# A change to a kernel

A Trainium2 kernel in Tile. Each change is traced through the code before it is run; then its result is given, and at the end why.

## The inputs

From the reference program:

~~~python
D_MODEL = 1024
BATCH = 1
SEQ = 512
DEPTH = 2
N_A = DEPTH // 2
N_B = DEPTH - N_A
EPS = 1e-6
D_FF = ((8 * D_MODEL + 3 * 256 - 1) // (3 * 256)) * 256
SSM_EXPAND = 2
D_INNER = SSM_EXPAND * D_MODEL
SSM_HEADDIM = 64
SSM_HEADS = D_INNER // SSM_HEADDIM
SSM_STATE = 128
SSM_GROUPS = 4
SSM_HPG = SSM_HEADS // SSM_GROUPS
CONV_W = 4
SSD_CHUNK = 256
D_XBC = D_INNER + 2 * SSM_GROUPS * SSM_STATE
D_SSM_IN = D_INNER + D_XBC + SSM_HEADS
NSA_HEADS = 16
NSA_KV_HEADS = 4
NSA_GROUP = NSA_HEADS // NSA_KV_HEADS
NSA_HEAD_DIM = 64
CMP_BLOCK = 32
CMP_STRIDE = 16
CMP_HIDDEN = 256
SEL_BLOCK = 64
N_SEL = 16
WINDOW = 512
Q_BLOCK = 128
N_BRANCH = 3
D_NSA_Q = NSA_HEADS * NSA_HEAD_DIM + NSA_HEADS * N_BRANCH
D_KV = 6 * NSA_KV_HEADS * NSA_HEAD_DIM
ROPE_THETA = 500000.0
ROT_DIMS = NSA_HEAD_DIM // 4
DEPTH_2 = 1
CHUNK = 64
GDN_HEADS = 4
GDN_HEAD_DIM = 128
GDN_WIDTH = GDN_HEADS * GDN_HEAD_DIM
GDN_CONV = 4
SB_HEADS = 8
SB_HEAD_DIM = 64
SB_WIDTH = SB_HEADS * SB_HEAD_DIM
def setup_inputs(seed=0):
    out = dict(first_inputs(seed))
    for name, value in second_inputs(seed + 1).items():
        if name != "x":
            out[name + "_2"] = value
    return out
def setup_inputs(seed=0):
    import zlib
    import numpy as np
    out = dict(_drawn_inputs(seed))
    spreads = {}
    factors = {'cmp_pos_k': 6.69,
     'norm_mix_pre_2': 4.022,
     'gdn_norm_w_2': 59.022,
     'norm_mix_post_2': 19.195,
     'norm_ffn_pre_2': 54.252,
     'norm_ffn_post_2': 103.796}
    for name, (base, spread) in spreads.items():
        noise = np.random.default_rng([zlib.crc32(name.encode()), seed]).standard_normal(out[name].shape)
        drawn = base * np.exp(spread * noise) if base else spread * noise
        out[name] = __import__('jax').numpy.asarray(drawn.astype(out[name].dtype))
    for name, factor in factors.items():
        out[name] = (out[name] * factor).astype(out[name].dtype)
    return out
~~~

## The kernel

This version passes the check below. Parts that the changes do not touch are left out, as marked.

~~~python
import math
from contextlib import ExitStack
from itertools import chain, islice
import numpy as np
import concourse.bass as bass
import concourse.tile as tile
from concourse import mybir
F32 = mybir.dt.float32
FR = mybir.dt.float32r
I32 = mybir.dt.int32
AF = mybir.ActivationFunctionType
ALU = mybir.AluOpType
AX = mybir.AxisListType
PSUM = bass.MemoryType.PSUM
NEG = -1.0e30
# ... lines 16 to 28 left out
def layout(i):
# ... lines 30 to 98 left out
    cm = np.where(16 * np.arange(32)[None, :] + 31 <= t[:, None], 0.0, NEG).astype(np.float32)
# ... lines 100 to 102 left out
    gm = [np.where(q < r, NEG, 0.0), np.where(q >= r, -NEG, 0.0), np.eye(64)[p % 64]]
# ... lines 104 to 111 left out
    d["k_sb"] = np.stack([p[:, None] > p[None, :], p[None, :] > p[:, None],
                          np.where(p[None, :] <= p[:, None], NEG, 0.0)], axis=1).astype(np.float32)
    d["k_qs"] = np.where(np.arange(32) < 2, 128.0 ** -0.5, 1.0).astype(np.float32)[:, None]
    d["k_ident"] = np.eye(128, dtype=np.float32)
    d["k_mask"] = np.where(p[None, :] < p[:, None], NEG, 0.0).astype(np.float32)
    d["k_sel"] = np.concatenate([np.eye(32)] * 2).astype(np.float32)
    return d
class Kern:
    def __init__(self, ctx, tc, A):
# ... lines 121 to 158 left out
        nc.scalar.activation(out=ct[:, 0], in_=self.cs, func=AF.Tanh, scale=0.5)
# ... lines 160 to 169 left out
    def touch(self, t):
        c = t[(slice(None),) + (0,) * (len(t.shape) - 2) + (slice(0, 1),)]
        if t.dtype == FR:
            self.nc.vector.tensor_tensor(out=c, in0=self.ones[:, 0:1], in1=self.ones[:, 0:1], op=ALU.subtract)
# ... lines 174 to 195 left out
    def wload(self, src, n=1024, eng=None):
# ... lines 197 to 200 left out
        (eng or nc.vector).tensor_tensor(out=t[:, 1, 0:n], in0=raw, in1=t[:, 0, 0:n], op=ALU.subtract)
        self.tick()
        return t
    def split(self, h, l, src):
        self.nc.scalar.activation(out=h, in_=src, func=AF.Copy)
        self.nc.vector.tensor_tensor(out=l, in0=src, in1=h, op=ALU.subtract)
# ... lines 207 to 211 left out
    def rsqrt(self, out, ss, mult, alloc=None):
# ... lines 213 to 231 left out
    def dot(self, w, out):
        self.nc.vector.scalar_tensor_tensor(out=w, in0=w, scalar=1.0, in1=self.cs, op0=ALU.mult, op1=ALU.mult,
                                            accum_out=out)
# ... lines 235 to 243 left out
    def shift_scale(self, sh_src, sc_src, bsh, bsc, norm, name):
        nc = self.nc
        T = self.const.tile([128, 8], F32, name="T" + name)
        G = self.const.tile([128, 8], F32, name="G" + name)
# ... lines 248 to 253 left out
    def start(self, weights):
# ... lines 255 to 259 left out
        G = self.const.tile([128, 8], F32, name="Gm0")
        T = self.const.tile([128, 8], F32, name="Tm0")
        tiles, done = [], []
        for kt in range(8):
# ... lines 264 to 277 left out
            nc.scalar.activation(out=v, in_=ps, func=AF.Identity, scale=G[:, k], bias=T[:, k])
# ... lines 279 to 327 left out
    def neg_rstd(self, src, mult, k):
# ... lines 329 to 332 left out
        for h in range(2):
            nc.scalar.activation(out=self.junk[k], in_=src[:, 512 * h:512 * h + 512], func=AF.Square,
                                 scale=math.sqrt(mult * big), accum_out=ss[:, h:h + 1])
# ... lines 336 to 343 left out
    def norm_T(self, i, sets):
        nc = self.nc
        tk = slice(128 * i, 128 * i + 128)
        for q in range(2):
# ... lines 348 to 352 left out
            for G, T, hT in sets:
                v = self.t2.tile([128, 4, 128], F32, name="v", tag="t2")
                for k in range(4):
                    kt = 4 * q + k
                    if T is None:
                        nc.scalar.activation(out=v[:, k], in_=ps[:, k], func=AF.Copy, scale=G[:, kt:kt + 1])
                    else:
                        nc.scalar.activation(out=v[:, k], in_=ps[:, k], func=AF.Identity,
                                             scale=G[:, kt:kt + 1], bias=T[:, kt:kt + 1])
# ... lines 362 to 444 left out
    def mamba(self, hT, first, gc, after):
        nc, A, tc = self.nc, self.A, self.tc
        with ExitStack() as es:
# ... lines 448 to 462 left out
            nc.scalar.activation(out=ea, in_=ea, func=AF.Exp)
# ... lines 464 to 472 left out
            nc.scalar.activation(out=e, in_=pd, func=AF.Abs, bias=hp[:, 0:1])
            nc.scalar.activation(out=e, in_=e, func=AF.Exp, scale=-1.0)
# ... lines 475 to 478 left out
            def decays():
# ... lines 480 to 492 left out
                nc.vector.tensor_tensor(out=acsR[32:64], in0=acs, in1=acsR[0:32], op=ALU.subtract)
# ... lines 494 to 507 left out
                nc.scalar.activation(out=tdt, in_=tdt, func=AF.Exp)
                nc.vector.tensor_tensor(out=tdt, in0=tdt, in1=dtok[:, 0:2], op=ALU.mult)
            nx = [0]
            def conv(ps, f, out):
# ... lines 512 to 515 left out
                nc.scalar.activation(out=acc, in_=ps, func=AF.Identity, scale=cw[:, f, 3:4], bias=cb_[:, f:f + 1])
# ... lines 517 to 529 left out
            def tiles(g, ts):
# ... lines 531 to 533 left out
                for t in ts:
# ... lines 535 to 546 left out
                    else:
                        th = self.t2.tile([128, 512], F32, name="cth", tag="t2")
                        nc.scalar.activation(out=th, in_=ps, func=AF.Tanh, scale=0.5)
# ... lines 550 to 552 left out
            def ssd(g):
# ... lines 554 to 595 left out
                def decayed(j):
                    M = []
                    for q in range(2):
# ... lines 599 to 607 left out
                        for c in range(2):
                            nc.scalar.activation(out=mb[:, c, 1], in_=pb[:, 256 * c + 128:256 * c + 256], func=AF.Exp,
                                                 bias=ntok[:, 2 * c, h:h + 1])
                        ce = two.tile([128, 256], F32, name="ce", tag="ce")
                        nc.scalar.activation(out=ce, in_=pb[:, 256:512], func=AF.Exp)
                        nc.scalar.activation(out=mb[:, :, 0::2], in_=mb[:, :, 0::2], func=AF.Exp)
# ... lines 614 to 621 left out
                for j in range(4):
# ... lines 623 to 625 left out
                    py = self.psC.tile([128, 512], F32, name="py", tag="c")
                    vs = [slice(128 * j + 64 * q, 128 * j + 64 * q + 64) for q in range(2)]
                    for c in range(2):
                        o = 256 * c
                        for q in range(2):
                            nc.tensor.matmul(py[64 * q:64 * q + 64, o:o + 256], lhsT=xdt[:, 2 * c, vs[q]],
                                             rhs=M[q][0][:, c, 0:256], start=True, stop=False)
                        for q in range(2):
                            nc.tensor.matmul(py[64 * q:64 * q + 64, o + 128:o + 256], lhsT=xdt[:, 2 * c + 1, vs[q]],
                                             rhs=M[q][0][:, c, 256:384], start=False, stop=(c == 0))
                    for q in range(2):
                        nc.tensor.matmul(py[64 * q:64 * q + 64, 256:512], lhsT=st[:, vs[q]], rhs=M[q][1],
                                         start=False, stop=True)
                    f = 4 * g + j
                    yv = two.tile([128, 512], F32, name="yv", tag="yv")
                    nc.vector.scalar_tensor_tensor(out=yv, in0=xs[j], scalar=dcol[:, f:f + 1], in1=py,
                                                   op0=ALU.mult, op1=ALU.add)
                    nc.vector.tensor_tensor(out=zs[j], in0=yv, in1=zs[j], op=ALU.mult)
                    if sqs is None:
                        sqs = one.tile([128, 512], F32, name="sqs", tag="sqs")
                        nc.scalar.activation(out=sqs, in_=zs[j], func=AF.Square)
                    else:
                        sq = two.tile([128, 512], F32, name="sq", tag="yv")
                        nc.scalar.activation(out=sq, in_=zs[j], func=AF.Square)
                        nc.vector.tensor_tensor(out=sqs, in0=sq, in1=sqs, op=ALU.add)
                    gh, gl = gT[j // 2][:, 0, j % 2], gT[j // 2][:, 1, j % 2]
                    nc.scalar.activation(out=gh, in_=zs[j], func=AF.Copy, scale=ncol[:, f:f + 1])
                    nc.vector.scalar_tensor_tensor(out=gl, in0=zs[j], scalar=ncol[:, f:f + 1],
                                                   in1=gh, op0=ALU.mult, op1=ALU.subtract)
                    if j < 3:
                        yield
                ps = self.psB.tile([128, 512], F32, name="px", tag="at")
                for i in range(4):
                    nc.tensor.matmul(ps[:, i:i + 1], lhsT=sqs[:, 128 * i:128 * i + 128], rhs=self.ones[:, 0:1],
                                     start=True, stop=True)
                rg = self.sm.tile([128, 4], F32, name="rg", tag="rg")
                self.rsqrt(rg, ps[:, 0:4], 0.25 / 512)
                nc.vector.tensor_scalar(out=rg, in0=rg, scalar1=0.5, scalar2=None, op0=ALU.mult)
                done[g] = gT, rg
                yield
            def output(g):
                gT, rg = done.pop(g)
                ws = [self.wload(A["ssm_out"][4 * g + j]) for j in range(4)]
                gp = None
                if g == 3:
                    self.load_x()
                    self.flush()
                    gp = self.rows(gc)
                yield from self.out_steps(gT, ws, 4, self.sink(ysum, g == 0, g == 3,
                                                               lambda i: (self.post(i, ysum[i], gp), after(i)),
                                                               rstd=rg))
            PAT = ((2, 1, 1, 1, 1, 2), (2, 3, 2, 2, 2, 2), (2, 3, 2, 2, 2, 2), (2, 3, 1, 1, 1, 0))
            for _ in tiles(0, range(6)):
                pass
            for g in range(4):
                dense = chain(output(g - 1) if g else (), tiles(g, range(6, 10)), tiles(g + 1, range(6)) if g < 3 else ())
                for n, _ in zip(PAT[g], ssd(g)):
                    for _ in islice(dense, n):
                        pass
                for _ in dense:
                    pass
            for _ in output(3):
                pass
    def proj_tok(self, hT, srcs, evac):
        ws = [self.wload(s, eng=self.nc.gpsimd) for s in srcs]
        for i in range(4):
            tk = slice(128 * i, 128 * i + 128)
            ps = self.psA.tile([128, 512], F32, name="ptok", tag="mm")[:, 0:256]
            for kt in range(8):
                h, w = hT[kt // 2][:, :, i, kt % 2], ws[kt // 4]
                a = slice((kt % 4) * 256, (kt % 4) * 256 + 256)
                self.mm3(ps, h[:, 0], h[:, 1], w[:, 0, a], w[:, 1, a], kt == 0, kt == 7)
            evac(i, ps)
    def spill_x(self):
        self.xd = self.dp.tile([512, 1024], F32, name="xd", tag="xd")
        for i in range(4):
            self.nc.sync.dma_start(out=self.xd[128 * i:128 * i + 128], in_=self.x[i])
    def nsa(self, hkv, query_input, gc, after):
        nc, A, tc = self.nc, self.A, self.tc
        with ExitStack() as es:
            P = lambda name, bufs: es.enter_context(tc.tile_pool(name=name, bufs=bufs))
            one, two, three, pp, pq = P("n1", 1), P("n2", 2), P("n3", 2), P("npp", 2), P("npt", 3)
            mrow = one.tile([128, 512], F32, name="mrow")
# ... lines 709 to 715 stand in the diff
            cmR = one.tile([128, 4, 32], FR, name="cmR")
            tmp = self.t2.tile([128, 512], F32, name="cmt", tag="t2")
            nc.sync.dma_start(out=tmp[:, 0:128], in_=A["k_cmask"].rearrange("p a b -> p (a b)"))
            nc.scalar.activation(out=cmR, in_=tmp[:, 0:128], func=AF.Copy)
            kcT = one.tile([128, 4, 2, 32], F32, name="kcT")
            vcr = one.tile([128, 4, 64], F32, name="vcr")
            vbd = one.tile([128, 4, 64], F32, name="vbd")
            nc.gpsimd.memset(kcT, 0.0)
            nc.gpsimd.memset(vcr, 0.0)
            nc.gpsimd.memset(vbd, 0.0)
            t2xs = []
            for z in range(2):
                t2x = self.s8.tile([128, 4, 512], F32, name="kc2", tag="s8")
                t2xs.append(t2x)
                nc.vector.memset(t2x[64:128, :, 511:512], 0.0)
                for m, ps in enumerate(self.proj_halves(hkv, [(A["w_kvT"][2 * z + m], 128) for m in range(2)])):
                    for e in range(2):
                        r = slice(64 * e, 64 * e + 64)
                        nc.scalar.activation(out=t2x[0:64, 2 * m + e], in_=ps[r], func=AF.Copy)
                        nc.vector.tensor_copy(t2x[64:128, 2 * m + e, 0:511], ps[r, 1:512])
            for z, nm in enumerate("kv"):
                t2x = t2xs[z]
                pe = two.tile([128, 16], F32, name="pe", tag="pe")
                w2 = self.t2.tile([128, 2, 64], F32, name="w2", tag="t2")
                nc.sync.dma_start(out=pe, in_=A["pe_" + nm])
                nc.sync.dma_start(out=w2, in_=A["w2_" + nm])
                ph = [self.psB.tile([128, 512], F32, name=f"ph{m}", tag="at") for m in range(2)]
                pa = self.t2.tile([128, 256], F32, name="pa", tag="t2")
                for j in range(16):
                    if j % 4 == 0:
                        w1 = self.raw(A["w1_" + nm][j // 4])
                    wj = w1[:, 256 * (j % 4):256 * (j % 4) + 256]
                    for m in range(2):
                        nc.tensor.matmul(ph[m][:, 0:124], lhsT=wj[:, 128 * m:128 * m + 128],
                                         rhs=t2x[:, :, 2 * j:2 * j + 481:16], start=(j == 0), stop=(j == 15))
                    if j == 0:
                        nc.vector.tensor_scalar(out=pa, in0=wj, scalar1=pe[:, 0:1], scalar2=None, op0=ALU.mult)
                    else:
                        nc.vector.scalar_tensor_tensor(out=pa, in0=wj, scalar=pe[:, j:j + 1], in1=pa,
                                                       op0=ALU.mult, op1=ALU.add)
                hid = self.t2.tile([128, 2, 124], F32, name="hid", tag="t2")
                pb = self.psB.tile([128, 512], F32, name="pbias", tag="at")
                for m in range(2):
                    nc.tensor.matmul(pb[:, m:m + 1], lhsT=pa[:, 128 * m:128 * m + 128], rhs=self.ones[:, 0:1],
                                     start=True, stop=True)
                bias = two.tile([128, 2], F32, name="bias", tag="bias")
                nc.vector.tensor_copy(bias, pb[:, 0:2])
                for m in range(2):
                    u = self.t2.tile([128, 124], F32, name="u", tag="t2")
                    th = self.t2.tile([128, 124], F32, name="th", tag="t2")
                    nc.vector.tensor_scalar(out=u, in0=ph[m][:, 0:124], scalar1=bias[:, m:m + 1], scalar2=0.5,
                                            op0=ALU.add, op1=ALU.mult)
                    nc.scalar.activation(out=th, in_=u, func=AF.Tanh)
                    nc.vector.scalar_tensor_tensor(out=hid[:, m], in0=th, scalar=1.0, in1=u,
                                                   op0=ALU.add, op1=ALU.mult)
                pc = self.psB.tile([128, 512], F32, name="pc", tag="at")
                if z == 0:
                    for m in range(2):
                        nc.tensor.matmul(pc[0:64, 0:124], lhsT=w2[:, m], rhs=hid[:, m], start=(m == 0), stop=(m == 1))
                    v = pc[0:64, 0:124].rearrange("p (h n) -> p h n", h=4)
                    nc.scalar.activation(out=kcT[0:64, :, 0, 0:31], in_=v, func=AF.Copy)
                    nc.vector.tensor_copy(kcT[64:128, :, 1, 0:31], v)
                else:
                    for g in range(4):
                        for m in range(2):
                            nc.tensor.matmul(pc[0:31, 64 * g:64 * g + 64], lhsT=hid[:, m, 31 * g:31 * g + 31],
                                             rhs=w2[:, m], start=(m == 0), stop=(m == 1))
                    for r in range(4):
                        nc.vector.tensor_copy(vcr[32 * r:32 * r + 31], pc[0:31, 0:256])
            hq = query_input()
            def rot(t):
                x1, x2 = t[:, :, :, 0:8], t[:, :, :, 8:16]
                cs, sn = [rope[:, k].unsqueeze(2).to_broadcast([128, 4, 4, 8]) for k in range(2)]
                tb = self.t2.tile([128, 4, 4, 4, 8], F32, name="rt", tag="t2")
                tt = [tb[:, k] for k in range(4)]
                for o, a, b in ((0, x1, cs), (1, x2, sn), (2, x2, cs), (3, x1, sn)):
                    nc.vector.tensor_tensor(out=tt[o], in0=a, in1=b, op=ALU.mult)
                nc.vector.tensor_tensor(out=x1, in0=tt[0], in1=tt[1], op=ALU.subtract)
                nc.vector.tensor_tensor(out=x2, in0=tt[2], in1=tt[3], op=ALU.add)
            def transp(dst, src, i, pool):
# ... lines 796 to 801 left out
            for b in range(2):
# ... lines 803 to 807 left out
                for i in range(4):
# ... lines 809 to 811 left out
                    nc.vector.tensor_tensor(out=sl, in0=src, in1=sh, op=ALU.subtract)
# ... lines 813 to 819 left out
            pg = self.psA.tile([128, 512], F32, name="pg", tag="mm")[0:48]
            self.proj_T(hq, w, pg, 48)
            gt = self.t2.tile([128, 512], F32, name="gt", tag="t2")[0:48]
            nc.scalar.activation(out=gt, in_=pg, func=AF.Tanh, scale=0.5)
            ps = self.psA.tile([128, 4, 128], F32, name="pgt", tag="mm")
            for i in range(4):
                nc.tensor.transpose(ps[:, i, 0:48], gt[:, 128 * i:128 * i + 128], self.ident[0:48, 0:48])
            gate = one.tile([128, 4, 48], F32, name="gate")
            nc.vector.tensor_scalar(out=gate, in0=ps[:, :, 0:48], scalar1=1.0, scalar2=0.5, op0=ALU.add, op1=ALU.mult)
            def cmp_p(g, qu):
                pss = self.psA.tile([128, 4, 4, 32], F32, name="psc", tag="mm")
                nc.tensor.matmul(pss, lhsT=self.identR, rhs=cmR.unsqueeze(2).to_broadcast([128, 4, 4, 32]),
                                 start=True, stop=False)
                for i in range(4):
                    for p in range(2):
                        nc.tensor.matmul(pss[:, i, 2 * p:2 * p + 2], lhsT=qu[p][:, 128 * i:128 * i + 128],
                                         rhs=kcT[:, g], start=False, stop=(i == 3 and p == 1))
                sm = lambda nm: self.sm.tile([128, 16], F32, name=nm, tag=nm)
                mx, sc = sm("cmx"), sm("csc")
                m4 = mx.rearrange("p (i j) -> p i j", i=4)
                nc.vector.tensor_reduce(out=m4, in_=pss[:, :, :, 0:31], axis=AX.X, op=ALU.max)
                nc.vector.tensor_scalar(out=mx, in0=mx, scalar1=-1.0e29, scalar2=None, op0=ALU.max)
                pc = self.t2.tile([128, 16, 32], F32, name="pcm", tag="t2")
                nc.gpsimd.memset(pc, 0.0)
                p3 = pc[:, :, 0:31]
                nc.vector.tensor_tensor(out=pc.rearrange("p (i j) n -> p i j n", i=4)[:, :, :, 0:31],
                                        in0=pss[:, :, :, 0:31],
                                        in1=m4.unsqueeze(3).to_broadcast([128, 4, 4, 31]), op=ALU.subtract)
                nc.scalar.activation(out=p3, in_=p3, func=AF.Exp)
                nc.vector.tensor_reduce(out=sc, in_=p3, axis=AX.X, op=ALU.add)
                nc.vector.tensor_scalar(out=sc, in0=sc, scalar1=1.0e-30, scalar2=None, op0=ALU.max)
                nc.vector.reciprocal(sc, sc)
                gv = gate.rearrange("p i (h b) -> p i h b", b=3)[:, :, 4 * g:4 * g + 4]
                nc.vector.tensor_tensor(out=sc.rearrange("p (i j) -> p i j", i=4),
                                        in0=sc.rearrange("p (i j) -> p i j", i=4), in1=gv[:, :, :, 0], op=ALU.mult)
                nc.vector.tensor_tensor(out=p3, in0=p3, in1=sc.unsqueeze(2).to_broadcast([128, 16, 31]), op=ALU.mult)
                ps = self.psA.tile([128, 512], F32, name="pct", tag="mm")
                for i in range(4):
                    nc.tensor.transpose(ps[:, 128 * i:128 * i + 128],
                                        pc[:, 4 * i:4 * i + 4].rearrange("p j n -> p (j n)"), self.ident)
                pcT = three.tile([128, 512], F32, name="pcT", tag="pcT")
                nc.scalar.activation(out=pcT, in_=ps, func=AF.Copy)
                return pcT
            def load_q(g):
                qt = one.tile([128, 4, 4, 64], F32, name="qtok", tag="ktok")
                self.proj_tok(hq, [A["w_q"][2 * g + j] for j in range(2)],
                              lambda i, ps: nc.scalar.activation(out=qt[:, i], in_=ps, func=AF.Copy, scale=0.125))
                qu = [self.t2.tile([128, 512], F32, name="qu", tag="t2") for p in range(2)]
                for p in range(2):
                    ps = self.psA.tile([128, 512], F32, name="pqu", tag="mm")
                    for i in range(4):
                        nc.tensor.transpose(ps[:, 128 * i:128 * i + 128],
                                            qt[:, i, 2 * p:2 * p + 2].rearrange("p h d -> p (h d)"), self.ident)
                    nc.vector.tensor_copy(qu[p], ps)
                rot(qt)
                qs = self.s8.tile([128, 4, 512], FR, name="qs", tag="s8")
                for i in range(4):
                    t = self.t2.tile([128, 4, 128], FR, name="qhl", tag="t2")
                    nc.scalar.activation(out=t[:, :, 0:64], in_=qt[:, i], func=AF.Copy)
                    nc.vector.tensor_tensor(out=t[:, :, 64:128], in0=qt[:, i], in1=t[:, :, 0:64], op=ALU.subtract)
                    transp(qs, t, i, (self.psA, "mm") if g else (self.psC, "c"))
                return cmp_p(g, qu), qs
            RO, BANKS = (0, 512, 128, 768), ((3,), (0, 2), (1,))
            KO = (0, 512, 896, 1152)
            def attend(g, pcT, qs):
                gv = gate.rearrange("p i (h b) -> p b i h", b=3)[:, :, :, 4 * g:4 * g + 4]
                oT = self.s8.tile([128, 2, 2, 512], FR, name="oT", tag="s8")
                for r in range(4):
                    nc.gpsimd.tensor_copy(vbd[32 * r:32 * r + 32, r], vcr[32 * r:32 * r + 32, g])
                def scores(j, b):
                    pr = pp.tile([128, 1280], F32, name="pr", tag="pr")
                    mx, su = [self.sm.tile([128, 4], F32, name=nm, tag=nm) for nm in ("amx", "asu")]
                    for rows in BANKS:
                        ps = self.psB.tile([128, 512], F32, name="pss", tag="at")
                        for i in rows:
                            n, o = 128 * i + 128, RO[i] - RO[rows[0]]
                            ls = qs[:, j, 128 * i:128 * i + 128]
                            for z in range(2):
                                nc.tensor.matmul(ps[:, o:o + n], lhsT=ls, rhs=kT[b][z][:, g, 0:n],
                                                 start=(z == 0), stop=(z == 1))
# ... lines 900 to 908 stand in the diff
                                                 op0=ALU.mult, op1=ALU.mult)
                    return pr
                def turn(pr):
                    pT = pq.tile([128, 1280], F32, name="pT", tag="pT")
                    for kts in ((0,), (1,), (2, 3)):
                        ps = self.psC.tile([128, 512], F32, name="ppt", tag="c")
                        k0 = KO[kts[0]]
                        for kt in kts:
                            for i in range(kt, 4):
                                c, r = KO[kt] - k0 + 128 * (i - kt), RO[i] + 128 * kt
                                nc.tensor.transpose(ps[:, c:c + 128], pr[:, r:r + 128], self.ident)
                        w = sum(512 - 128 * kt for kt in kts)
                        nc.scalar.activation(out=pT[:, k0:k0 + w], in_=ps[:, 0:w], func=AF.Copy)
                    return pT
                def values(p, b, pTs, po):
                    if b == 0:
                        nc.tensor.matmul(po, lhsT=vbd[:, 2 * p:2 * p + 2].rearrange("p e d -> p (e d)"), rhs=pcT,
                                         start=True, stop=False)
                    for kt in range(4):
                        for e in range(2):
                            nc.tensor.matmul(po[64 * e:64 * e + 64, 128 * kt:512],
                                             lhsT=V[b][:, kt, 64 * g:64 * g + 64], rhs=pTs[e][:, KO[kt]:KO[kt] + 512 - 128 * kt],
                                             start=False, stop=(b == 1 and kt == 3))
                    if b == 1:
                        self.split(oT[:, 0, p], oT[:, 1, p], po)
                todo = [(p, b, e) for p in range(2) for b in range(2) for e in range(2)]
                prs, pTs, pos = [], [], []
                for n in range(len(todo) + 2):
                    if n < len(todo):
                        p, b, e = todo[n]
                        prs.append(scores(2 * p + e, b))
                    if 0 < n <= len(todo):
                        pTs.append(turn(prs[n - 1]))
                    if n >= 3 and n % 2:
                        p, b, _ = todo[n - 3]
                        if b == 0:
                            pos.append(self.psD.tile([128, 512], F32, name="po", tag="o"))
                        values(p, b, pTs[n - 3:n - 1], pos[-1])
                return oT
            ysum = None
            qn = [load_q(0)]
            oTs = []
            for g in range(4):
                oTs.append(attend(g, *qn[g]))
                for n in ((1, 2), (3,), (), ())[g]:
                    qn.append(load_q(n))
                if g % 2:
                    if ysum is None:
                        ysum = self.new_y()
                    ws = [self.wload(A["w_o"][4 * (g // 2) + k]) for k in range(4)]
                    if g == 3:
                        self.load_x(self.xd)
                        self.flush()
                        gp = self.rows(gc)
                    self.out_chunk(oTs, ws, 4, self.sink(ysum, g == 1, g == 3,
                                                         lambda i: (self.post(i, ysum[i], gp), after(i))))
                    oTs = []
    def selector(self, pool, name="sel"):
        sel = pool.tile([64, 32], FR, name=name)
        t = self.t2.tile([128, 512], F32, name="seltmp", tag="t2")
        self.nc.sync.dma_start(out=t[0:64, 0:32], in_=self.A["k_sel"])
        self.nc.scalar.activation(out=sel, in_=t[0:64, 0:32], func=AF.Copy)
        return sel
    def rows_hl(self, out, src):
        self.nc.scalar.activation(out=out[0:32], in_=src, func=AF.Copy)
        self.nc.vector.tensor_tensor(out=out[32:64], in0=src, in1=out[0:32], op=ALU.subtract)
    def mix2(self, hT, gc, after):
        nc, A, tc = self.nc, self.A, self.tc
        with ExitStack() as outer:
            self.psum(3, 2)
            ya = self.gdn_sc(hT)
            self.psum(2, 2, 1)
            yb = self.stick(hT)
            self.psum(5)
            pool = outer.enter_context(tc.tile_pool(name="mg", bufs=1))
            tp = outer.enter_context(tc.tile_pool(name="mt", bufs=3))
            ys = (ya[0], yb, ya[1])
            mT = [pool.tile([128, 2, 2, 512], FR, name=f"mT{k}") for k in range(4)]
            for mp in range(4):
                wb = [self.wload(A["w_br"][b, mp]) for b in range(3)]
                for z in range(2):
                    m = 2 * mp + z
                    acc = tp.tile([128, 512], F32, name="macc", tag="macc")
                    for b in range(3):
# ... lines 993 to 996 left out
                        nc.scalar.activation(out=th, in_=pg, func=AF.Tanh, scale=0.5)
# ... lines 998 to 1015 left out
    def gdn_sc(self, hT):
        nc, A, tc = self.nc, self.A, self.tc
        with ExitStack() as es:
# ... lines 1019 to 1023 left out
            for o in (0, 128):
                nc.scalar.activation(out=sel2[:, :, o:o + 64], in_=sel2[:, :, o:o + 64], func=AF.Copy, scale=0.0)
# ... lines 1026 to 1041 left out
            nc.scalar.activation(out=ea, in_=ea, func=AF.Exp)
# ... lines 1043 to 1055 left out
            nc.scalar.activation(out=e, in_=pd[0:32], func=AF.Abs, bias=hp[:, 0:1])
            nc.scalar.activation(out=e, in_=e, func=AF.Exp, scale=-1.0)
            nc.vector.tensor_scalar(out=rl, in0=pd[0:32], scalar1=hp[:, 0:1], scalar2=0.0, op0=ALU.add, op1=ALU.max)
            nc.scalar.activation(out=row[32:64], in_=pd[32:64], func=AF.Tanh, scale=0.5)
# ... lines 1060 to 1065 left out
            def decays():
# ... lines 1067 to 1075 left out
                nc.scalar.activation(out=row[64:96], in_=g, func=AF.Exp)
                g3 = g.rearrange("p (c t) -> p c t", t=64)
                d3 = T2("gd").rearrange("p (c t) -> p c t", t=64)
                nc.vector.tensor_tensor(out=d3, in0=g3[:, :, 63:64].to_broadcast([32, 8, 64]), in1=g3, op=ALU.subtract)
                nc.scalar.activation(out=row[96:128], in_=d3.rearrange("p c t -> p (c t)"), func=AF.Exp)
# ... lines 1081 to 1099 left out
            def project(pr):
                H = heads[pr]
                ssq = self.psC.tile([128, 512], F32, name="ssq", tag="c")[0:32]
                for n in range(6):
# ... lines 1104 to 1118 left out
                    nc.scalar.activation(out=acc, in_=ps, func=AF.Copy, scale=cw[:, t, 3:4])
# ... lines 1120 to 1129 left out
                for e in range(2):
# ... lines 1131 to 1134 left out
                    nc.scalar.activation(out=th, in_=ps, func=AF.Tanh, scale=0.5)
# ... lines 1136 to 1148 left out
            def short(j):
# ... lines 1150 to 1163 left out
                nc.scalar.activation(out=acc, in_=xq[:, 3:515], func=AF.Copy, scale=sw[:, j, 2:3])
# ... lines 1165 to 1189 left out
    def gdn_pair(self, pr, H, W, y, one, two, three, R, sel, sel2, km, kb, kmR, col, beg, glast, gR, eR, nw):
# ... lines 1191 to 1203 left out
        for z in range(2):
# ... lines 1205 to 1212 left out
            nc.vector.tensor_tensor(out=t, in0=ps, in1=bc(0), op=ALU.subtract)
            nc.scalar.activation(out=t, in_=t, func=AF.Exp, scale=1.0 - 2.0 * z)
# ... lines 1215 to 1234 left out
        for lv in range(6):
# ... lines 1236 to 1240 left out
            if lv == 0:
# ... lines 1242 to 1244 left out
                nc.vector.tensor_tensor(out=flat(X), in0=idt, in1=t, op=ALU.subtract)
                pt = bank("pet")
                each(pt, E, None)
                nc.vector.tensor_tensor(out=flat(XT), in0=idt, in1=flat(pt), op=ALU.subtract)
# ... lines 1249 to 1255 left out
            if lv < 5:
# ... lines 1257 to 1259 left out
                nc.vector.tensor_tensor(out=XT, in0=XT, in1=pt, op=ALU.subtract)
                nc.vector.tensor_tensor(out=X, in0=X, in1=px, op=ALU.subtract)
                wide(Xb, X)
            else:
                for p in range(2):
                    nc.vector.tensor_tensor(out=Xb[par(p), :, :, p], in0=XT[par(p)], in1=pt[par(p)], op=ALU.subtract)
# ... lines 1266 to 1289 left out
        for c in range(8):
            i, p = c // 2, c % 2
            tk = slice(64 * c, 64 * c + 64)
            for e in range(2):
# ... lines 1294 to 1296 left out
                else:
# ... lines 1298 to 1300 left out
                    nc.vector.tensor_tensor(out=vn, in0=u[e][par(p), i], in1=pv[par(p)], op=ALU.subtract)
# ... lines 1302 to 1317 left out
                if p:
                    jk = one.tile([128, 128], F32, name="gjk", tag="gjk")
                    nc.scalar.activation(out=jk, in_=ot[e][:, i], func=AF.Square, accum_out=ss[:, e, i:i + 1])
# ... lines 1321 to 1334 left out
    def stick(self, hT):
        nc, A, tc = self.nc, self.A, self.tc
        with ExitStack() as es:
# ... lines 1338 to 1358 left out
            def load(pr):
# ... lines 1360 to 1365 left out
                for e in range(2):
# ... lines 1367 to 1370 left out
                    nc.vector.tensor_tensor(out=ks[o], in0=pk[r], in1=ks[r], op=ALU.subtract)
                    nc.scalar.activation(out=qs[r], in_=pq[r], func=AF.Copy, scale=0.125)
                    nc.vector.scalar_tensor_tensor(out=ql[r], in0=pq[r], scalar=0.125, in1=qs[r],
                                                   op0=ALU.mult, op1=ALU.subtract)
                    nc.scalar.activation(out=qs[o], in_=pq[r], func=AF.Copy, scale=0.125)
# ... lines 1376 to 1378 left out
            for pr in range(4):
                po = self.psD.tile([128, 512], F32, name="po", tag="o")
                for e in range(2):
                    ks, qs, ql, r = st[e]
                    hl, att = {}, {}
                    for ui, (q0, segs) in enumerate(units):
# ... lines 1385 to 1395 left out
                        nc.scalar.activation(out=ls, in_=ls, func=AF.Exp, scale=-1.0)
                        nc.scalar.activation(out=ls, in_=ls, func=AF.Ln, bias=1.0)
                        nc.vector.scalar_tensor_tensor(out=ls, in0=pz, scalar=0.0, in1=ls,
                                                       op0=ALU.min, op1=ALU.subtract)
                        lm = two.tile([128, 512], F32, name="lm", tag="lm")[:, 0:n]
                        nc.vector.tensor_tensor(out=lm, in0=ls, in1=pz, op=ALU.subtract)
# ... lines 1402 to 1426 left out
                        nc.scalar.activation(out=ls, in_=ls, func=AF.Exp)
# ... lines 1428 to 1475 left out
def build(tc, A, phases=(0, 1, 2)):
    with ExitStack() as ctx:
# ... lines 1478 to 1511 left out
        for l in phases:
# ... lines 1513 to 1521 left out
            if l == 1:
                G, T = nxt_m1 or mods(1, 0, 0, "m1")
# ... lines 1524 to 1574 left out
~~~

## The check

Each version is built for the chip and then run in the instruction-level simulator with its race detector on. The run must end, and the outputs must be finite and agree with the reference within bounds. A version can fail by a data race, a semaphore race, a deadlock, NaN or inf, wrong values, a read of memory that it has not written, or a refusal by the build. The simulator fills memory that was never written with NaN and refuses most reads of bytes that still belong to an earlier tile. Tile gives a tile its slot at its first write; tiles of one tag take their slots in the order in which the code first writes them, while other ready work may be reordered; a deadlock over slots is found when the kernel is built.

## Change 1, to the kernel above

~~~diff
--- before.py
+++ after.py
@@ -709,7 +709,7 @@
             nc.gpsimd.memset(mrow, 0.0)
             pm = self.psB.tile([128, 512], F32, name="pm", tag="at")
             nc.tensor.transpose(pm[:, 0:128], self.maskR.bitcast(F32), self.ident)
-            nc.vector.tensor_copy(mrow[:, 384:512], pm[:, 0:128])
+            nc.vector.tensor_scalar(out=mrow[:, 384:512], in0=pm[:, 0:128], scalar1=-1.0, scalar2=None, op0=ALU.mult)
             ENG = [nc.gpsimd, nc.gpsimd, nc.gpsimd, nc.gpsimd]
             rope = one.tile([128, 2, 4, 8], F32, name="rope")
             nc.sync.dma_start(out=rope, in_=A["k_rope"])
@@ -900,9 +900,10 @@
                         for i in rows:
                             n, o = 128 * i + 128, RO[i] - RO[rows[0]]
                             p = pr[:, RO[i]:RO[i] + n]
-                            nc.vector.tensor_tensor_reduce(out=p, in0=ps[:, o:o + n], in1=mrow[:, 512 - n:512], scale=-1.0,
-                                                           scalar=-NEG, op0=ALU.add, op1=ALU.min, accum_out=mx[:, i:i + 1])
-                            nc.scalar.activation(out=p, in_=p, func=AF.Exp, bias=mx[:, i:i + 1], scale=-1.0,
+                            nc.vector.tensor_tensor_reduce(out=p, in0=ps[:, o:o + n], in1=mrow[:, 512 - n:512], scale=1.0,
+                                                           scalar=NEG, op0=ALU.subtract, op1=ALU.max, accum_out=mx[:, i:i + 1])
+                            nc.vector.tensor_scalar(out=mx[:, i:i+1], in0=mx[:, i:i+1], scalar1=-1.0, scalar2=None, op0=ALU.mult)
+                            nc.scalar.activation(out=p, in_=p, func=AF.Exp, bias=mx[:, i:i + 1], scale=1.0,
                                                  accum_out=su[:, i:i + 1])
                             nc.vector.reciprocal(su[:, i:i + 1], su[:, i:i + 1])
                             ENG[i].tensor_scalar(out=p, in0=p, scalar1=su[:, i:i + 1], scalar2=gv[:, 1 + b, i, j:j + 1],
~~~

### Trace

1. The diff, hunk by hunk.
 - Hunk 1, the setup in `nsa`: the copy `pm[:, 0:128]` → `mrow[:, 384:512]` becomes a VectorE `tensor_scalar` that multiplies by -1.0. It touches one `psB` bank (tag `at`) and the `mrow` tile in pool `n1`.
 - Hunk 2a, `scores`: `tensor_tensor_reduce` goes from scale -1.0, seed `-NEG`, add/min to scale 1.0, seed `NEG`, subtract/max. It touches `ps`, `mrow`, `pr` and `mx[:, i:i + 1]`.
 - Hunk 2b: a new in-place `tensor_scalar` negates `mx[:, i:i+1]`.
 - Hunk 2c: the Exp keeps its bias column, and its scale becomes 1.0.
 No tile, tag, pool, shape or hand-written semaphore is added.

2. Hunk 1, operands. The input is fp32 PSUM [128,128] and the output fp32 SBUF [128,128]. The Trainium skill's PSUM page lets VectorE read PSUM and limits an instruction to one PSUM tensor input; here there is one. The bytes of `pm[:, 0:128]` are written just before by `nc.tensor.transpose(pm[:, 0:128], ...)`, the same producer the old copy had. `mrow` was wholly memset to 0.0 before this, so columns 0:384 hold 0.0. Operands are legal and all bytes written.

3. Hunk 1, values. `k_mask` is NEG where `p[None, :] < p[:, None]`, meaning column below row. The lines that load `maskR` are left out; its name and use suggest it holds this. Transposed, `mrow` has NEG where column exceeds row, the causal mask. After the change those entries are +1.0e30 and the rest are -0.0. Does another reader of `mrow` still expect the old sign? The printed readers in `nsa` are the memset, this line and the reduce; `cmp_p` masks with `cmR` instead. Some lines in `nsa` are left out, and no printed reader is missed.

4. Hunk 2a, values, old form. The old line gives p = -(s + m) and mx = min(1.0e30, min p) = -max(s + m); Exp with scale -1.0 and bias mx gives exp(s + m - max). That only makes sense if `scale` multiplies after `op0`. In the new form the scale is 1.0, so its place no longer matters. p = s - (-m) = s + m, with `in0 - in1` the order that the kernel's other `subtract` calls use. mx = max(NEG, max p).

5. First trip, `BANKS[0] = (3,)`: i=3, n=512, o=0, p = `pr[:, 768:1280]`, mask `mrow[:, 0:512]`. Columns 0:384 subtract 0.0; 384:512 hold the diagonal block. Middle trip, rows (0, 2): i=0 has n=128, o=0, `mrow[:, 384:512]`; i=2 has n=384, o=128, `ps[:, 128:512]`, `pr[:, 128:512]`. Last trip, i=1: n=256, o=0, `pr[:, 512:768]`. These slices tile 1280 columns as before, and each diagonal block meets the negated mask.

6. Can the seed or a masked entry give inf? A masked entry is s - 1.0e30, finite in fp32; the diagonal is never masked, so the maximum is a real score. The negated maximum is finite, and exp(p + mx) has arguments at most about 0. Masked ones underflow to 0, and `su` is at least about 1, so the reciprocal is finite.

7. Hunk 2b, order. Does the Exp read `mx` before the negation? The reduce writes `mx[:, i:i + 1]`, the new line reads and rewrites the same column, and the Exp reads it as bias. The Trainium skill's Vector page warns that a [P,1] statistic used by the next VectorE op without a semaphore is read stale. Tile tracks RAW, WAR and WAW on tile accesses and generates the waits, so accumulator → negation → Exp is a tracked chain. The bias stays a [128,1] fp32 column. Exactly one negation happens per column, since each i occurs once in `BANKS` and `mx` is allocated per `scores` call.

8. Operand check of the new forms. The reduce has `ps` as its only PSUM tensor; `mrow` and `pr` are both SBUF starting at partition 0, so quadrants agree. An exact in-place [128,1] `tensor_scalar` with one immediate is elementwise. `max` is a fold that a seeded accumulator can hold just as `min` was. The Trainium skill does not say which ALU pairs this reduce accepts; `subtract` as `op0` is seen in printed `scalar_tensor_tensor` calls as `op1`.

9. Slots. No tile's first write moves: `pr` and `mx` are still first written by the reduce, `su` by the Exp. No cycle over `at`, `amx` or `pr` is added. Two short VectorE lines cost time only.

10. Weighing: the riskiest access is the Exp's bias read of the column negated in place, closed by Tile's tracked dependency in step 7; the sign algebra closes in steps 3 to 5. A residual doubt is the builder's acceptance of subtract/max. The forecast is a pass.

Verdict before the run: it passes the check (chance of passing: 91 in 100).

### Result

The version passed the check.

## Why change 1 passed

A near version produced NaN or inf:

~~~text
NonfiniteError: dt.float32@pr_7955_set+768:[[1280, 128], [1, 512]]_acted has 56896 nonfinite elements, 86.81640625%
~~~

From that version to this one:

~~~diff
--- before.py
+++ after.py
@@ -710,5 +710,5 @@
             pm = self.psB.tile([128, 512], F32, name="pm", tag="at")
             nc.tensor.transpose(pm[:, 0:128], self.maskR.bitcast(F32), self.ident)
-            nc.vector.tensor_copy(mrow[:, 384:512], pm[:, 0:128])
+            nc.vector.tensor_scalar(out=mrow[:, 384:512], in0=pm[:, 0:128], scalar1=-1.0, scalar2=None, op0=ALU.mult)
             ENG = [nc.gpsimd, nc.gpsimd, nc.gpsimd, nc.gpsimd]
             rope = one.tile([128, 2, 4, 8], F32, name="rope")
@@ -903,5 +903,6 @@
                             nc.vector.tensor_tensor_reduce(out=p, in0=ps[:, o:o + n], in1=mrow[:, 512 - n:512], scale=1.0,
                                                            scalar=NEG, op0=ALU.subtract, op1=ALU.max, accum_out=mx[:, i:i + 1])
-                            nc.scalar.activation(out=p, in_=p, func=AF.Exp, bias=mx[:, i:i + 1], scale=-1.0,
+                            nc.vector.tensor_scalar(out=mx[:, i:i+1], in0=mx[:, i:i+1], scalar1=-1.0, scalar2=None, op0=ALU.mult)
+                            nc.scalar.activation(out=p, in_=p, func=AF.Exp, bias=mx[:, i:i + 1], scale=1.0,
                                                  accum_out=su[:, i:i + 1])
                             nc.vector.reciprocal(su[:, i:i + 1], su[:, i:i + 1])
~~~

The riskiest point is sign agreement. The code now computes `in0 - in1` with `op0=ALU.subtract`, so `mrow` must hold +1.0e30 where it used to hold NEG. The `scalar1=-1.0` line in the setup does that, and masked entries become s - 1.0e30. The max is then a real score, the new `mx` multiply negates it, and Exp with `scale=1.0` takes exp(p - max), at most about 1.

The near version subtracted an un-negated mask, so masked entries became s + 1.0e30 and won the max. Its Exp, with scale -1.0 and bias `mx`, gave exp(1.0e30 - s), which is inf at every unmasked entry of a row that has a masked one.

The count fits exactly. For i=3 (`pr` +768, 512 columns) the unmasked entries are 128·384 + 8256 = 57408. Row 127 has no masked column, so its 512 entries stay finite, leaving 56896, the printed number and 86.81640625% of 65536.

The reduce, the negation and the Exp touch the same `mx` column. Tile tracks those accesses and emits the waits, so the VectorE stale-statistic hazard of the Trainium skill's Vector page does not arise. The near version lacked both the mask negation and the `mx` negation, and no run separates the two.

On a chip. No chip run of this version is shown, and a pass in the simulator leaves that open.

The trace in hindsight. The forecast was right. Steps 3 to 6 decided it: negated mask, subtract, max, a single negation, finite exponent; step 7 closed the ordering.

Step 3 is false in "The printed readers in `nsa` are the memset, this line and the reduce": the first two write `mrow`, and the reduce is the only printed reader. Step 8 is false in "`subtract` as `op0` is seen": the printed `scalar_tensor_tensor` calls have `subtract` only as `op1`.

Step 3 rested on a guess about `maskR`, whose fill is left out; the count of 56896 fits that guess exactly. Step 4 inferred where `scale` acts from the old line. The pass settles step 8's doubt: the build accepts subtract with max in this reduce.

To carry over. When a masked softmax's reduce goes from add/min on negated scores to subtract/max, check the sign of the stored mask, of the accumulated maximum and of the Exp scale together. Evaluate one masked and one unmasked entry, and a row with no masked entry.
